# A change to a kernel

A Trainium2 kernel in raw Bass for eight cores. Each change is traced through the code before it is run; then its result is given, and at the end why.

## The inputs

From the reference program:

~~~python
D_MODEL = 1024
BATCH = 1
SEQ = 16384
DEPTH = 1
DEC_BATCH = 8
DEC_SEQ = 32
PAST_LEN = 4096
CHUNK = 64
MIX_WIDTH = D_MODEL
CONV_WIDTH = MIX_WIDTH // 2
CONV_HEADS = 8
CONV_K = 3
CONV_HIST = CONV_K - 1
POOL_WIDTH = MIX_WIDTH - CONV_WIDTH
POOL_WINDOWS = (2, 4, 8, 16)
POOL_GROUPS = len(POOL_WINDOWS)
POOL_GROUP = POOL_WIDTH // POOL_GROUPS
POOL_HIST = max(POOL_WINDOWS) - 1
IN_COLS = 3 * CONV_WIDTH + POOL_WIDTH
D_FF = 4 * D_MODEL
PLE_DIM = 256
EPS = 1e-6
kernel_name = "hybrid_conv_pool_streaming_encoder_step"
def setup_inputs(seed: int = 0) -> dict:
    key = jax.random.key(seed)
    ks = jax.random.split(key, 24)
    f32 = jnp.float32
    nrm = lambda k, s, sc: jax.random.normal(k, s, f32) * sc
    gain = lambda k, s: 1.0 + 0.05 * jax.random.normal(k, s, f32)
    return {
        "x_prompt": nrm(ks[0], (BATCH, SEQ, D_MODEL), 1.0),
        "x_sample": nrm(ks[1], (DEC_BATCH, DEC_SEQ, D_MODEL), 1.0),
        "state_conv": nrm(ks[2], (DEPTH, DEC_BATCH, CONV_HIST, CONV_WIDTH), 1.0),
        "state_pool": nrm(ks[3], (DEPTH, DEC_BATCH, POOL_HIST, POOL_WIDTH), 1.0),
        "p_prompt": nrm(ks[4], (DEPTH, BATCH, SEQ, PLE_DIM), 1.0),
        "p_sample": nrm(ks[5], (DEPTH, DEC_BATCH, DEC_SEQ, PLE_DIM), 1.0),
        "g_mix": gain(ks[6], (DEPTH, D_MODEL)),
        "w_in": nrm(ks[7], (DEPTH, D_MODEL, IN_COLS), D_MODEL ** -0.5),
        "w_conv": nrm(ks[8], (DEPTH, CONV_K, CONV_WIDTH), CONV_K ** -0.5),
        "w_pool": nrm(ks[9], (DEPTH, POOL_GROUPS, POOL_GROUP, POOL_GROUP), POOL_GROUP ** -0.5),
        "pool_scale": gain(ks[10], (DEPTH, POOL_WIDTH)),
        "w_out": nrm(ks[11], (DEPTH, MIX_WIDTH, D_MODEL), MIX_WIDTH ** -0.5),
        "g_mlp": gain(ks[12], (DEPTH, D_MODEL)),
        "w_up": nrm(ks[13], (DEPTH, D_MODEL, D_FF), D_MODEL ** -0.5),
        "w_down": nrm(ks[14], (DEPTH, D_FF, D_MODEL), D_FF ** -0.5),
        "g_ple": gain(ks[15], (DEPTH, D_MODEL)),
        "w_ple": nrm(ks[16], (DEPTH, PLE_DIM, D_MODEL), PLE_DIM ** -0.5),
        "w_ple_gate": nrm(ks[17], (DEPTH, D_MODEL, D_MODEL), D_MODEL ** -0.5),
        "g_final": gain(ks[18], (D_MODEL,)),
    }
~~~

## The kernel

This version passes the check below. Parts that the changes do not touch are left out, as marked.

~~~python
import contextlib
import numpy as np
import concourse.bass as bass
import concourse.mybir as mybir
from concourse.bass_utils import run_bass_kernel_spmd
F32 = mybir.dt.float32
BF16 = mybir.dt.bfloat16
AF = mybir.ActivationFunctionType
ALU = mybir.AluOpType
NCORES = 8
D = 1024
KD = 8
# ... lines 13 to 16 left out
NT = 5
TS = (416, 416, 416, 416, 416)
# ... lines 19 to 21 left out
TM = max(TS)
L = NT - 1
# ... lines 24 to 27 left out
NI4 = D // 256
# ... lines 29 to 44 left out
MS = (352, 352, 344, 344, 344, 344)
NM = len(MS)
MO = tuple(sum(MS[:m]) for m in range(NM + 1))
MM = max(MS)
PAIRS = NM // 2
# ... lines 50 to 52 left out
NI = {tg: m for m, tg in enumerate(NORMS)}
SECOND = {(4, 2), (1, 3), (3, 3)}
BEFORE = {m: max(i for i in range(m) if (NORMS[i] in SECOND) == (tg in SECOND)) if tg not in ((0, 0), (4, 2)) else 0 for tg, m in NI.items()}
UPS = [(p, c, h) for p in range(PAIRS) for ss in ([(0, 1), *((q,) for q in range(2, 8))] if p == 0 else [(q,) for q in range(8)])
       for h in range(2) for q in ss for c in range(4 * q, 4 * q + 4)]
# ... lines 58 to 63 stand in the diff
        self.h, self.top = h, {}
    def wait_ge(self, sem, n):
        if self.top.get(sem, 0) < n:
            self.top[sem] = n
            self.h.wait_ge(sem, n)
class Bump:
# ... lines 70 to 72 left out
    def take(self, nbytes):
        nbytes = (nbytes + 31) // 32 * 32
        o = self.p
        self.p += nbytes
        assert self.p <= self.limit, ("SBUF arena overflow", self.p, self.limit)
        return o
class Ctx:
    pass
def build_program():
# ... lines 82 to 87 left out
    def sem(name):
        return stack.enter_context(nc.semaphore(name))
    xt = [din("xt%d" % t, (128, KD * (TS[t] if t else TW0))) for t in range(NT)]
    ppt = [din("ppt%d" % t, (128, 2 * TS[t])) for t in range(NT)]
# ... lines 92 to 99 left out
    PS = [stack.enter_context(nc.psum_tensor("ps%d" % i, [128, 512], F32)) for i in range(8)]
# ... lines 101 to 103 left out
    def vbf(off, n):
        return arena[:, off // 4: off // 4 + n // 2].bitcast(BF16)
    per = Bump(0, ARENA_BYTES)
    W = [TW0] + list(TS[1:])
# ... lines 108 to 112 left out
    gcol = cst[:, 148:180].rearrange("p (g k) -> p g k", g=4)
# ... lines 114 to 123 left out
    T_o = per.take(6656 + 2 * KD * TW0)
    HA_o = (T_o + 6656, T_o)
    HZ = [vbf(HA_o[i], KD * W[i]).rearrange("p (k n) -> p k n", k=KD) for i in range(2)]
# ... lines 127 to 145 left out
    for i, c in enumerate((CP, CS)):
        c.so = vf32(so_o[i], 68).rearrange("p (c n) -> p c n", c=4)
    mix0_o = r.take(2 * KD * TM)
    MIX = [vbf(o, KD * TM).rearrange("p (k n) -> p k n", k=KD) for o in (mix0_o, mix1_o)]
    wout = vbf(r.take(16384), 8192).rearrange("p (h k n) -> p h k n", h=2, k=KD)
    q = Bump(U_o, ARENA_BYTES)
    F_o = {key: q.take(BT) for key in ((1, 0), (0, 0), (0, 1), (1, 1))}
    N_o = q.take(8192)
    NS = [vbf(N_o + 4096 * i, 2048).rearrange("p (k n) -> p k n", k=16) for i in range(2)]
    wple = vbf(q.take(4096), 2048).rearrange("p (k n) -> p k n", k=2)
    PT = [vbf(q.take(4 * TM), 2 * TM).rearrange("p (k n) -> p k n", k=2) for _ in range(2)]
    def units(off, p):
        return vbf(off, 16 * MS[2 * p]).rearrange("p (k n) -> p k n", k=16)
    def FB_(p, par, half):
        return units(F_o[par, half], p)
# ... lines 161 to 173 stand in the diff
        return xt_(t, full)[:, k, :]
    def xm(m, k):
        return X[:, k, NHALO + MO[m]:NHALO + MO[m] + MS[m]]
    def width(t, g):
        return W[t] if g == 0 else MS[t] if g == 1 else TS[t]
    def scale_at(t, g):
        if g == 0:
            return RT[2 * (t % 2)]
        if g == 1:
            return RM[t % 4]
        if g == 2:
            return RX if t == L else RT[t]
        return R3[t % 2]
    def sq_at(t, g):
        return SQB if (t, g) in SECOND else SQA
    cst_in, wpl_in, gate_in, ple_in = sem("cst_in"), sem("wpl_in"), sem("gate_in"), sem("ple_in")
    x0_in = [sem("x0_in%d" % i) for i in range(4)]
    x_in = [None] + [[sem("x%d_in%d" % (t, h)) for h in range(2)] for t in range(1, NT)]
# ... lines 192 to 198 stand in the diff
    pm_mm, o_mm, n_mm, u_mm, d_mm, g_mm = (sem(s + "_mm") for s in ("pm", "o", "n", "u", "d", "g"))
    sq0, sq0v, sq0a = sem("sq0"), sem("sq0v"), sem("sq0a")
    sq, nadd, nsum = sem("sq"), [sem("nadd0"), sem("nadd1")], sem("nsum")
    ln, scale, scale2 = sem("ln"), sem("scale"), sem("scale2")
    xg = [sem("xg%d" % t) for t in range(NT)]
    z_ev = {kind: sem("z_ev_" + kind) for kind in "uvcb"}
    tree, diff, fix, tap0, taps, acc, keep_u, keep_c, pm_ev = (
        sem(s) for s in ("tree", "diff", "fix", "tap0", "taps", "acc", "keep_u", "keep_c", "pm_ev"))
    z_ev_s = {kind: sem("zs_ev_" + kind) for kind in "uvcb"}
    tree_s, diff_s, tap0_s, taps_s, acc_s = (sem(s + "_s") for s in ("tree", "diff", "tap0", "taps", "acc"))
    so_done, so_done_s = sem("so_done"), sem("so_done_s")
    o_ev = sem("o_ev")
# ... lines 211 to 221 stand in the diff
        return [(z_ev[kind], 4 * t + c + 1)] + ([(z_ev_s[kind], c + 1)] if t == L else [])
    def tensor(h):
        pe = Seen(h)
        busy, kept, rot = [[] for _ in range(8)], {ACCB, ACCB + 1}, [0]
        def bank(name, evicted):
            while rot[0] % 8 in kept:
                rot[0] += 1
            b = rot[0] % 8
            rot[0] += 1
            for s, n in busy[b]:
                pe.wait_ge(s, n)
            busy[b] = evicted
            BANK[name] = b
            return PS[b]
        def z(t, i):
            kind, c = ZORDER[i]
            ps = bank(("z", t, kind, c), taken(kind, t, c))
            pe.wait_ge(win_in[i // 2], 16)
            for k in range(KD):
                pe.wait_ge(xg[t], k + 1 if (t, i) == (0, 0) else KD)
                m = h.matmul(ps[:, 0:W[t]], lhsT=win[:, i // 2, k, i % 2 * 128:i % 2 * 128 + 128], rhs=HZ[t % 2][:, k, 0:W[t]],
                             start=(k == 0), stop=(k == 7))
            m.then_inc(z_mm[kind], 1)
# ... lines 245 to 267 left out
        def total(t, g):
            m, n = NI[t, g], width(t, g)
            ps = bank(("n", t, g), [(y_done, 8 * t + 8)] if g == 3 else [(ln, m + 1)])
            pe.wait_ge(ones_set, 1)
            pe.wait_ge(nsum, m)
            h.matmul(ps[:, 0:n], lhsT=ones, rhs=scale_at(t, g)[:, 0:n], start=True, stop=True).then_inc(n_mm, 1)
        def up(u):
            p, c, half = UPS[u]
            m, n = 2 * p + half, 16 * p + c // 4
            ps = bank(("u", u), [(relu, u + 1)])
            pe.wait_ge(ring_in[n % 4], 16 * (n // 4 + 1))
            w = RING[n % 4].rearrange("p (k n) -> p k n", k=KD)
            for k in range(KD):
                pe.wait_ge(h_done, KD * m + k + 1)
# ... lines 282 to 296 stand in the diff
            elif j == M2:
                pe.wait_ge(ring_in[(ev + 1) % 4], 16 * (ev // 4 + 1))
                w, f = wb[:, :, 0:128], FB_(p, 1, 0)
            elif j == M6:
                pe.wait_ge(s_sum[2], 4 * p + i + 1)
                w, f = NS[1], TB(p, 2)
            elif j == M5:
                pe.wait_ge(s_sum[1], 4 * p + i + 1)
                w, f = wa[:, :, 128:256], TB(p, 1)
            elif j == M7:
                pe.wait_ge(s_sum[3], 4 * p + i + 1)
                w, f = NS[0], TB(p, 3)
            elif j == M3:
                pe.wait_ge(s_sum[4], 4 * p + i + 1)
                pe.wait_ge(f_done, UPP * (p + 1))
                w, f = wb[:, :, 0:128], FB_(p, 1, 1)
            else:
                w, f = wb[:, :, 128:256], TB(p, 4)
            for k in range(16):
                if j in (M1, M2):
                    pe.wait_ge(f_done, UI[p, 2 * k + (j == M2), 0] + 1)
                elif j != M3:
                    pe.wait_ge(t_sum[{M6: 2, M5: 1, M7: 3, M4: 4}[j]], 4 * p + k // 4 + 1)
                mm = h.matmul(ps[:, 0:n], lhsT=w[:, k, :], rhs=f[:, k, :], start=(first and k == 0), stop=(k == 15), skip_group_check=not first)
            mm.then_inc(d_mm, 1)
# ... lines 322 to 336 stand in the diff
            a = (0, 2, 4, 6)[q]
            pe.wait_ge(ones_set, 1)
# ... lines 339 to 342 left out
        def warm(k, times):
            pe.wait_ge(xg[0], k + 1)
            for _ in range(times):
                h.matmul(PS[ACCB + 1][:, 0:TS[0]], lhsT=HZ[0][:, k, 0:128], rhs=HZ[0][:, k, 0:TS[0]], start=True, stop=True)
        ps = bank(("n", 0, 0), [(ln, 1)])
        kept.add(BANK["n", 0, 0])
# ... lines 349 to 391 left out
        for p in range(PAIRS):
            for v in range(8 if p == 0 else 0, UPP):
                up(UPP * p + v)
                if p == 0 and v in (28, 42, 56):
# ... lines 396 to 408 stand in the diff
                if t >= 2 and d == 7:
                    kept.discard(BANK["n", t - 2, 3])
                if t and d == 6:
                    total(t - 1, 3)
                    kept.add(BANK["n", t - 1, 3])
        ps = bank(("n", L, 3), [])
        for k in range(KD):
            if k in (0, 1, 2, 4, 5):
                pe.wait_ge(fsq, (1, 2, 3, 0, 4, 5)[k])
            elif k == 7:
# ... lines 419 to 421 left out
            m = h.matmul(ps[:, 0:TS[L]], lhsT=ones, rhs=SQA[:, k * TM:k * TM + TS[L]], start=(k == 0), stop=(k == 7))
        m.then_inc(n_mm, 1)
    def adder(e, h, t, g, half, part):
        m, n, sqs = NI[t, g], width(t, g), sq_at(t, g)
        base = 4 * half * TM
        if part < 2:
            w = (2 * n, n)[part]
            e.wait_ge(sq, 2 * m - 1 + half)
            e.wait_ge(nadd[half], 2 * (m - 1) + part)
            h.tensor_tensor(out=sqs[:, base:base + w], in0=sqs[:, base:base + w], in1=sqs[:, base + w:base + 2 * w], op=ALU.add).then_inc(nadd[half], 1)
            return
        e.wait_ge(nadd[0], 2 * m)
        e.wait_ge(nadd[1], 2 * m)
        if g == 0 and t >= 2:
            e.wait_ge(acc, 4 * (t - 1))
        if g == 1 and t >= 4:
            e.wait_ge(h_done, KD * (t - 3))
        if g == 2:
            e.wait_ge(z_ev["b"], 4 * NT)
            e.wait_ge(z_ev_s["b"], 4)
        if g == 3 and t >= 2:
            e.wait_ge(scale, NI[t - 2, 3] + 1)
        h.tensor_tensor(out=scale_at(t, g)[:, 0:n], in0=sqs[:, 0:n], in1=sqs[:, 4 * TM:4 * TM + n], op=ALU.add).then_inc(nsum, 1)
# ... lines 445 to 461 left out
    def vector(h):
        v = Seen(h)
        def ev(t, kind, c, sample=False):
# ... lines 465 to 471 left out
            v.wait_ge(z_mm[kind], 4 * t + c + 1)
            src = ps[:, z0 - lead:z0 + N]
            if kind == "u":
                v.wait_ge(scale, t + 1)
# ... lines 476 to 492 left out
        def dif(t, c, sample=False):
# ... lines 494 to 497 left out
            h.scalar_tensor_tensor(out=C.dT[:, c, 0:n], in0=C.S[:, c % 2, 15:15 + n], scalar=1.0 / WINDOWS[c], in1=C.U[:, c, 15:15 + n],
                                   op0=ALU.mult, op1=ALU.subtract).then_inc(diff_s if sample else diff, 1)
        def tap(t, c, j, sample=False):
# ... lines 501 to 504 left out
            if j < 3:
                v.wait_ge(tap0_s if sample else tap0, b + c + 1)
                v.wait_ge(done, 2 * (b + c) + j - 1)
                h.scalar_tensor_tensor(out=ps, in0=C.hcv[:, c, j:j + n], scalar=ccol[:, 4 * j + c:4 * j + c + 1], in1=ps,
                                       op0=ALU.mult, op1=ALU.add).then_inc(done, 1)
# ... lines 510 to 513 left out
            h.tensor_tensor(out=C.acc[:, c % 2, 0:n], in0=ps, in1=RT[2 * (t % 2)][:, z0:z0 + n], op=ALU.mult).then_inc(acc_s if sample else acc, 1)
# ... lines 515 to 517 left out
        def o_add(t, d):
            v.wait_ge(o_mm, 8 * t + d + 1)
            h.tensor_tensor(out=xs(t, d), in0=xs(t, d), in1=PS[BANK["o", t, d]][:, 0:TS[t]], op=ALU.add).then_inc(o_ev, 1)
        def state_out(C, n, which, done):
            v.wait_ge(z_ev_s["c"] if C is CS else z_ev["c"], 4 if C is CS else 4 * NT)
            h.tensor_copy(out=C.so[:, :, 0:2], in_=C.hcv[:, :, n:n + 2]).then_inc(done, 1)
        def state_out2(C, n, done):
            v.wait_ge(z_ev_s["u"] if C is CS else z_ev["u"], 4 if C is CS else 4 * NT)
            v.wait_ge(done, 1)
            h.tensor_copy(out=C.so[:, :, 2:17], in_=C.U[:, :, n:n + 15]).then_inc(done, 1)
        def xh(m, k):
            p = m // 2
            v.wait_ge(scale, NI[m, 1] + 1)
            v.wait_ge(o_ev, 8 * (m if p == 0 else 3 if p == 1 else 4) + (8 if p else k + 1))
# ... lines 532 to 538 stand in the diff
            n = MS[2 * UPS[u][0]]
            v.wait_ge(u_mm, u + 1)
            v.wait_ge(f_done, u - 5)
            h.tensor_scalar_max(out=TMP[u % 6][:, 0:n], in0=PS[BANK["u", u]][:, 0:n], scalar1=0.0).then_inc(relu, 1)
        def hidden_sum(p, j, q):
            ks = slice(4 * q, 4 * q + 4)
            v.wait_ge(f_done, UPP * (p + 1) if j == 4 else UI[p, 8 * q + 7, 1] + 1)
            if j == 1:
                v.wait_ge(nsum, NI[5, 1] if p == 0 else NI[2, 2] if p == 2 else 0)
                a, b = FB_(p, 0, 1), FB_(p, 0, 0)
            elif j == 2:
                v.wait_ge(t_sum[1], 4 * p + q + 1)
                v.wait_ge(u_mm, UPP * (p + 1))
                a, b = FB_(p, 1, 1), TB(p, 1)
            elif j == 3:
                v.wait_ge(t_sum[1], 4 * p + q + 1)
                a, b = FB_(p, 1, 1), FB_(p, 0, 1)
            else:
                v.wait_ge(t_sum[2], 4 * p + q + 1)
                v.wait_ge(nsum, NI[5, 1])
# ... lines 559 to 565 stand in the diff
            if j != 3:
                v.wait_ge(ring_in[(ev + 1) % 4], 16 * (ev // 4 + 1))
            if j == 3:
# ... lines 569 to 604 stand in the diff
            ps = PS[BANK["e", t, d]][:, 0:TS[t]]
            h.tensor_tensor(out=ps if t == L and d >= 6 else TMG[q % 6], in0=ps, in1=TMG[q % 6], op=ALU.mult).then_inc(g_mul, 1)
        def y(t, k):
            v.wait_ge(scale, NI[t, 3] + 1)
            h.scalar_tensor_tensor(out=xs(t, k), in0=xs(t, k), scalar=gcol[:, 3, k:k + 1], in1=PS[BANK["n", t, 3]][:, 0:TS[t]],
                                   op0=ALU.mult, op1=ALU.mult).then_inc(y_done, 1)
        h.memset(epsb, EPS).then_inc(eps_set, 1)
        h.memset(ones, 1.0 / D).then_inc(ones_set, 1)
# ... lines 613 to 615 left out
        for q, (a, b) in enumerate(((0, 1), (2, 3), (4, 5), (6, 1))):
            if q:
                v.wait_ge(x0_in[q], 16)
                if q == 3:
                    v.wait_ge(sq0a, 1)
                h.tensor_tensor(out=SQ[:, min(a, b):max(a, b) + 1:abs(a - b), :], in0=X[:, 2 * q:2 * q + 2, 0:TW0],
                                in1=X[:, 2 * q:2 * q + 2, 0:TW0], op=ALU.mult).then_inc(sq0v, 1)
# ... lines 623 to 836 left out
        for u in range(2, 8):
            up_relu(u)
            if u >= 4:
                xh(1, u - 4)
        for k in range(4, 8):
            xh(1, k)
        for d in range(KD):
            o_add(L, d)
# ... lines 845 to 907 stand in the diff
            v.wait_ge(x_ev, 8 * L + d)
            h.tensor_tensor(out=xs(L, d), in0=xs(L, d), in1=PS[BANK["e", L, d]][:, 0:n], op=ALU.add).then_inc(x_ev, 1)
        v.wait_ge(x_ev, 8 * NT)
        v.wait_ge(nsum, NI[2, 3])
        v.wait_ge(n_mm, NI[2, 3] + 1)
        h.tensor_tensor(out=SQA[:, 7 * TM:8 * TM], in0=xs(L, 7), in1=xs(L, 7), op=ALU.mult).then_inc(fsqd, 1)
        for k in range(KD):
            y(L - 1, k)
        for k in (0, 2, 4, 6, 7):
# ... lines 917 to 919 left out
            h.scalar_tensor_tensor(out=xs(L, k), in0=xs(L, k), scalar=gcol[:, 3, k:k + 1], in1=PS[BANK["n", L, 3]][:, 0:n],
                                   op0=ALU.mult, op1=ALU.mult).then_inc(yv, 1)
    def second_half(t, ev, tap, o_add):
# ... lines 923 to 935 left out
        tap(t, 3, 2)
        tap(t, 3, 3)
# ... lines 938 to 958 stand in the diff
                a.wait_ge(x_in[t][half], 16)
                src = xt_(t, True)
            elif g == 1:
                a.wait_ge(o_ev, 8 * (0, 1, 2, 3, 4, 4)[t] + 4 * half + 4)
                src = X[:, :, NHALO + MO[t]:NHALO + MO[t + 1]]
            else:
                if g == 2:
                    a.wait_ge(d_ev, XDONE if t >= 3 else 28 if t == 0 else 56)
                    a.wait_ge(d_mm, XDONE if t >= 3 else 56)
                else:
                    a.wait_ge(x_ev, 8 * t + 4 * half + 4)
                src = xt_(t)
            a.wait_ge(nsum, BEFORE[m])
            if m == 1:
                a.wait_ge(n_mm, 1)
            out = sq_at(t, g)[:, 4 * half * TM:4 * half * TM + 4 * n].rearrange("p (k n) -> p k n", k=4)
            h.activation(out=out, in_=src[:, 4 * half:4 * half + 4, :], func=AF.Square).then_inc(sq, 1)
        def root(t, g):
            m, n = NI[t, g], width(t, g)
            dst, ps = scale_at(t, g)[:, 0:n], PS[BANK["n", t, g]][:, 0:n]
            a.wait_ge(eps_set, 1)
            a.wait_ge(n_mm, m + 1)
            h.activation(out=dst, in_=ps, func=AF.Ln, bias=epsb[:, 0:1]).then_inc(ln, 1)
            a.wait_ge(ln, m + 1)
            h.activation(out=ps if g == 3 else dst, in_=dst, func=AF.Exp, scale=-0.5).then_inc(scale, 1)
            if g == 0:
                a.wait_ge(scale, m + 1)
                if t >= 2:
                    a.wait_ge(z_ev["v"], 4 * (t - 1))
                h.activation(out=RT[2 * (t % 2) + 1][:, 0:n], in_=dst, func=AF.Square).then_inc(scale2, 1)
        def roll_u(t, c):
# ... lines 990 to 992 left out
            h.copy(out=CP.U[:, c, 0:15], in_=CP.U[:, c, TS[t]:TS[t] + 15]).then_inc(keep_u, 1)
        def roll_c(t, c):
            a.wait_ge(taps, 2 * (4 * t + c) + 2)
            h.copy(out=CP.hcv[:, c, 0:2], in_=CP.hcv[:, c, TS[t]:TS[t] + 2]).then_inc(keep_c, 1)
        def tap_0(t, c, sample=False):
# ... lines 998 to 1006 left out
            if t == 0 and c == 1:
                a.wait_ge(z_mm["u"], 1)
            h.activation(out=PS[ACCB + c % 2][:, mo:mo + n], in_=C.hcv[:, c, 0:n], func=AF.Copy,
                         scale=ccol[:, c:c + 1]).then_inc(tap0_s if sample else tap0, 1)
        def pool_mix(t, c):
            a.wait_ge(pm_mm, 4 * t + c + 1)
            a.wait_ge(o_mm, 8 * (t - 1))
            h.activation(out=MIX[t % 2][:, 4 + c, 0:TS[t]], in_=PS[BANK["pm", t, c]][:, 0:TS[t]], func=AF.Copy,
                         scale=ccol[:, 12 + c:13 + c]).then_inc(pm_ev, 1)
        def hidden(u):
            p, c, half = UPS[u]
            n = MS[2 * p]
            a.wait_ge(relu, u + 1)
            if u < 8:
                a.wait_ge(diff, 4 * NT)
                a.wait_ge(o_mm, 8 * L)
            else:
                a.wait_ge(o_mm, 8 * NT)
# ... lines 1025 to 1048 stand in the diff
        roll_u(0, 3)
        roll_c(0, 1)
        root(1, 0)
# ... lines 1052 to 1059 left out
        pool_mix(0, 3)
        roll_u(1, 1)
        roll_u(1, 2)
# ... lines 1063 to 1073 stand in the diff
        roll_u(1, 3)
        squares(3, 0, 1)
        tap_0(1, 2)
        root(2, 0)
        roll_c(1, 2)
# ... lines 1079 to 1093 stand in the diff
            squares(*((4, 0) if t == 2 else (0, 1)), 0)
            roll_u(t, 1)
            squares(*((4, 0) if t == 2 else (0, 1)), 1)
# ... lines 1097 to 1101 left out
            if t == 3:
                roll_c(t, 0)
                squares(1, 1, 0)
                squares(1, 1, 1)
                roll_c(t, 1)
                roll_u(t, 3)
                squares(2, 1, 0)
# ... lines 1109 to 1138 left out
        root(2, 1)
        for p in range(PAIRS):
            for v in range(8 if p == 0 else 0, UPP):
                hidden(UPP * p + v)
                if p == 0 and v in (12, 26, 40):
                    for half in range(2):
                        squares({12: 3, 26: 4, 40: 5}[v], 1, half)
                if p == 0 and v in (30, 44, 58):
                    root({30: 3, 44: 4, 58: 5}[v], 1)
                if p == 2 and v in (6, 20, 34):
                    for half in range(2):
# ... lines 1150 to 1173 stand in the diff
        n = TS[L]
        def final_square(k):
            a.wait_ge(x_ev, 8 * L + k + 1)
            a.wait_ge(nsum, NI[2, 3])
            h.activation(out=SQA[:, k * TM:k * TM + n], in_=xs(L, k), func=AF.Square).then_inc(fsq, 1)
        def final_g(k):
            a.wait_ge(x_ev, 8 * L + k + 1)
            a.wait_ge(fsq, 5 if k == 5 else 2 if k == 1 else 0)
# ... lines 1182 to 1191 stand in the diff
        final_g(5)
        rt, ps = R3[L % 2], PS[BANK["n", L, 3]][:, 0:n]
        a.wait_ge(n_mm, len(NORMS) + 1)
        a.wait_ge(scale, NI[2, 3] + 1)
        h.activation(out=rt[:, 0:n], in_=ps, func=AF.Ln, bias=epsb[:, 0:1]).then_inc(ln, 1)
        a.wait_ge(ln, len(NORMS) + 1)
        h.activation(out=ps, in_=rt[:, 0:n], func=AF.Exp, scale=-0.5).then_inc(fin_ps, 1)
        a.wait_ge(fin_ps, 1)
        h.activation(out=rt[:, 0:n], in_=rt[:, 0:n], func=AF.Exp, scale=-0.5).then_inc(fin_sb, 1)
    def gpsimd(h):
        p = Seen(h)
        loaded = [0]
        def load_win(i):
            h.dma_start(out=win[:, i, :, :], in_=w_in[i].rearrange("p (k n) -> p k n", k=KD)).then_inc(win_in[i], 16)
        def load(count=1):
            for n in range(loaded[0], loaded[0] + count):
                p_, i = divmod(n, 16)
                if n < 4:
                    p.wait_ge(z_mm["u"], 4 * NT)
                    if n >= 1:
                        p.wait_ge(z_mm["v"], 4 * L + (2 if n == 1 else 4))
                        p.wait_ge(z_mm["c"], 4 * L + (4 if n == 3 else 2))
                    if n >= 2:
                        p.wait_ge(z_mm["b"], 4 * L + (4 if n == 3 else 2))
                else:
                    was, j = divmod(n - 4, 16)
# ... lines 1218 to 1233 stand in the diff
        def repair(c, j):
            tmp = CP.S[:, 1 - c % 2, 15:31]
            if j == 0:
                p.wait_ge(cst_in, 16)
                p.wait_ge(tree, tree_at(c, c) + 1)
                h.tensor_tensor(out=tmp, in0=CP.S[:, c % 2, 15:31], in1=invc[:, c, :], op=ALU.mult).then_inc(fix, 1)
# ... lines 1240 to 1243 left out
        def g_add(t, d):
            q = 8 * t + d
            p.wait_ge(g_mul, q + 1)
            h.tensor_tensor(out=xs(t, d), in0=xs(t, d), in1=TMG[q % 6], op=ALU.add).then_inc(x_ev, 1)
        def norm_adds(t, g, *parts):
            for half, part in parts:
                adder(p, h, t, g, half, part)
        for i in range(8):
# ... lines 1252 to 1257 stand in the diff
        add(0, 0, 0)
        repair(0, 0)
# ... lines 1260 to 1313 left out
        p.wait_ge(o_mm, 8 * NT)
        h.dma_start(out=wple, in_=w_ple.rearrange("p (k n) -> p k n", k=2)).then_inc(ple_in, 16)
        load_p(0)
        load_p(1)
# ... lines 1318 to 1323 left out
        load(2)
        norm_adds(1, 2, *ALLP)
# ... lines 1326 to 1333 stand in the diff
                norm_adds(3, 2, (0, 1), (1, 1), (0, 2))
                for d in range(1, 4):
                    g_add(0, d)
                norm_adds(4, 2, (0, 1), (1, 1), (0, 2))
            else:
                g_add(t, 0)
                norm_adds(t - 1, 3, (1, 0))
                g_add(t, 1)
# ... lines 1342 to 1349 stand in the diff
                g_add(t, 5)
                norm_adds(t, 3, (0, 1))
                g_add(t, 6)
                g_add(t, 7)
        n = TS[L]
        def square(k, done):
            h.tensor_tensor(out=SQA[:, k * TM:k * TM + n], in0=xs(L, k), in1=xs(L, k), op=ALU.mult).then_inc(done, 1)
        p.wait_ge(nsum, NI[2, 3])
        p.wait_ge(x_ev, 8 * L + 4)
# ... lines 1359 to 1361 left out
        p.wait_ge(x_ev, 8 * L + 7)
        square(6, fsqp)
        for i, k in enumerate((1, 3, 5)):
            p.wait_ge(ya, i + 1)
            p.wait_ge(fin_sb, 1)
            h.tensor_tensor(out=xs(L, k), in0=xs(L, k), in1=R3[L % 2][:, 0:n], op=ALU.mult).then_inc(yp, 1)
    def sync(h):
        s = Seen(h)
# ... lines 1370 to 1379 stand in the diff
                s.wait_ge(x_in[t - 1][1], 16)
            for f in range(2):
                h.dma_start(out=xt_(t)[:, 4 * f:4 * f + 4, :],
                            in_=xt[t][:, 4 * f * TS[t]:(4 * f + 4) * TS[t]].rearrange("p (k n) -> p k n", k=4)).then_inc(x_in[t][f], 16)
# ... lines 1384 to 1387 left out
        for t in range(L):
            for k in range(0, KD, 2):
                s.wait_ge(y_done, 8 * t + k + 2)
                h.dma_start(out=yt[t][:, k * TS[t]:(k + 2) * TS[t]].rearrange("p (k n) -> p k n", k=2), in_=xt_(t)[:, k:k + 2, :]).then_inc(stored, 16)
        n = TS[L]
        for k in (0, 2, 1, 4, 6, 3, 7, 5):
# ... lines 1394 to 1397 left out
            h.dma_start(out=yt[L][:, k * n:(k + 1) * n], in_=xs(L, k)).then_inc(stored, 16)
# ... lines 1399 to 1461 left out
~~~

## The check

Each version is built for the chip and then run in the instruction-level simulator with its race detector on. The run must end, and the outputs must be finite and agree with the reference within bounds. A version can fail by a data race, a semaphore race, a deadlock, NaN or inf, wrong values, a read of memory that it has not written, or a refusal by the build. The simulator fills memory that was never written with NaN and refuses most reads of bytes that still belong to an earlier tile.

## Change 1, to the kernel above

~~~diff
--- before.py
+++ after.py
@@ -58,6 +58,10 @@
 UI = {u: i for i, u in enumerate(UPS)}
 UPP = len(UPS) // PAIRS
 M1, M2, M6, M5, M7, M3, M4 = range(7)
+DORD = [(i, j) for i in range(D // 256) for j in range(7)]
+DORD.remove((1, M1))
+DORD.insert(2, (1, M1))
+DI = {ij: n for n, ij in enumerate(DORD)}
 XDONE = 28 * PAIRS
 class Seen:
     def __init__(self, h):
@@ -161,13 +165,15 @@
     def TB(p, j):
         return FB_(p, 0, 1) if j == 3 else units(T_o + BT * {2: 0, 1: 1, 4: 2}[j], p)
     g = Bump(U_o, U_o + 4 * BT)
-    HG = [vbf(o, KD * TM).rearrange("p (k n) -> p k n", k=KD) for o in (N_o, T_o, T_o + 6656, g.take(2 * KD * TM), g.take(2 * KD * TM))]
+    HG = [vbf(o, KD * TM).rearrange("p (k n) -> p k n", k=KD) for o in (T_o, T_o + 6656, N_o, g.take(2 * KD * TM), g.take(2 * KD * TM))]
     SQA = vf32(SQ_o, KD * TM)
     SQ = SQA[:, 0:7 * TW0].rearrange("p (k n) -> p k n", k=7)
     SQB = vf32(g.take(KD * TM * 4), KD * TM)
     TMG = [vf32(g.take(TM * 4), TM) for _ in range(6)]
     RX = vf32(g.take(TM * 4), TM)
     R3 = [vf32(g.take(TM * 4), TM) for _ in range(2)]
+    PT += [vbf(g.take(4 * TM), 2 * TM).rearrange("p (k n) -> p k n", k=2) for _ in range(2)]
+    PT.append(PT[0])
     def xt_(t, full=False):
         return X[:, :, 0 if full and t == 0 else NHALO + OFF[t]:NHALO + OFF[t] + TS[t]]
     def xs(t, k, full=False):
@@ -192,7 +198,7 @@
     win_in = [sem("win_in%d" % i) for i in range(8)]
     wout_in = [sem("wout_in%d" % i) for i in range(2)]
     ring_in = [sem("ring_in%d" % i) for i in range(4)]
-    p_in = [sem("p_in%d" % i) for i in range(2)]
+    p_in = [sem("p_in%d" % t) for t in range(NT)]
     stored = sem("stored")
     eps_set, ones_set, hist_set = sem("eps_set"), sem("ones_set"), sem("hist_set")
     z_mm = {kind: sem("z_mm_" + kind) for kind in "uvcb"}
@@ -211,11 +217,13 @@
     h_done, relu, f_done, d_ev = sem("h_done"), sem("relu"), sem("f_done"), sem("d_ev")
     t_sum = [None] + [sem("t_sum%d" % j) for j in range(1, 5)]
     s_sum = [None] + [sem("s_sum%d" % j) for j in range(1, 5)]
-    g_sc, g_sig, g_mul, x_ev = sem("g_sc"), sem("g_sig"), sem("g_mul"), sem("x_ev")
+    gh_done, g_sig, g_mul, x_ev = sem("gh_done"), sem("g_sig"), sem("g_mul"), sem("x_ev")
     y_sc, y_done = sem("y_sc"), sem("y_done")
     fsq, fsqp, fsqd, exp_table, fin_ps, fin_sb = (sem(s) for s in ("fsq", "fsqp", "fsqd", "exp_table", "fin_ps", "fin_sb"))
     yv, yp, ya = sem("yv"), sem("yp"), sem("ya")
     BANK = {}
+    def nth(p, i, j):
+        return 28 * p + DI[i, j] + 1
     def tree_at(c, k):
         return c * (c + 1) // 2 + k
     def taken(kind, t, c):
@@ -282,15 +290,15 @@
                 mm = h.matmul(ps[:, 0:MS[m]], lhsT=w[:, k, c % 4 * 128:c % 4 * 128 + 128], rhs=hm(m)[:, k, :], start=(k == 0), stop=(k == 7))
             mm.then_inc(u_mm, 1)
         def product(p, i, j):
-            at, n, ev = 28 * p + 7 * i, MS[2 * p], 16 * p + 8 + 2 * i
+            n, ev = MS[2 * p], 16 * p + 8 + 2 * i
             wa, wb = RING[ev % 4].rearrange("p (k n) -> p k n", k=16), RING[(ev + 1) % 4].rearrange("p (k n) -> p k n", k=16)
             which = {M1: "b", M6: "b", M7: "b", M4: "b", M2: "a", M5: "c", M3: "c"}[j]
             first = j in (M1, M2, M5)
             if first:
-                ps = bank((which, p, i), [(d_ev, at + {"b": M4, "a": M2, "c": M3}[which] + 1)])
+                ps = bank((which, p, i), [(d_ev, nth(p, i, {"b": M4, "a": M2, "c": M3}[which]))])
             else:
                 ps = PS[BANK[which, p, i]]
-                pe.wait_ge(d_ev, at + {M6: M1, M7: M6, M4: M7, M3: M5}[j] + 1)
+                pe.wait_ge(d_ev, nth(p, i, {M6: M1, M7: M6, M4: M7, M3: M5}[j]))
             if j == M1:
                 pe.wait_ge(ring_in[ev % 4], 16 * (ev // 4 + 1))
                 w, f = wa[:, :, 0:128], FB_(p, 0, 0)
@@ -322,15 +330,15 @@
         def embed(t, d):
             ps = bank(("e", t, d), [(x_ev if t == L and d >= 6 else g_mul, 8 * t + d + 1)])
             pe.wait_ge(ple_in, 16)
-            pe.wait_ge(p_in[t % 2], 16 * (t // 2 + 1))
+            pe.wait_ge(p_in[t], 16)
             for k in range(2):
-                m = h.matmul(ps[:, 0:TS[t]], lhsT=wple[:, k, d * 128:(d + 1) * 128], rhs=PT[t % 2][:, k, 0:TS[t]], start=(k == 0), stop=(k == 1))
+                m = h.matmul(ps[:, 0:TS[t]], lhsT=wple[:, k, d * 128:(d + 1) * 128], rhs=PT[t][:, k, 0:TS[t]], start=(k == 0), stop=(k == 1))
         def gate(t, d):
             embed(t, d)
-            ps = bank(("g", t, d), [(g_sc, 8 * t + d + 1)])
+            ps = bank(("g", t, d), [(g_sig, 8 * t + d + 1)])
             pe.wait_ge(gate_in, 16)
             for k in range(KD):
-                pe.wait_ge(xg[t], KD + k + 1)
+                pe.wait_ge(gh_done, KD * t + k + 1)
                 m = h.matmul(ps[:, 0:TS[t]], lhsT=wgate[:, k, d * 128:(d + 1) * 128], rhs=HG[t][:, k, :], start=(k == 0), stop=(k == 7))
             m.then_inc(g_mm, 1)
         def quarter(ps, q):
@@ -396,13 +404,12 @@
                     total({28: 3, 42: 4, 56: 5}[v], 1)
                 if p == 2 and v in (22, 36, 50):
                     total({22: 0, 36: 1, 50: 2}[v], 2)
-            for i in range(NI4):
-                for j in range(7):
-                    product(p, i, j)
+            for i, j in DORD:
+                product(p, i, j)
         for t in range(NT):
             for d in range(KD):
                 gate(t, d)
-                if (t, d) == (0, 7):
+                if (t, d) == (0, 6):
                     total(3, 2)
                 if (t, d) == (1, 1):
                     total(4, 2)
@@ -532,7 +539,7 @@
             if p == 0:
                 v.wait_ge(z_mm["b"], 4 * (L + m))
             else:
-                v.wait_ge(d_mm, 28 * (p - 1) + 7 * 3 + M6 + 1)
+                v.wait_ge(d_mm, nth(p - 1, NI4 - 1, M6))
             h.scalar_tensor_tensor(out=hm(m)[:, k, :], in0=xm(m, k), scalar=gcol[:, 1, k:k + 1], in1=RM[m % 4][:, 0:MS[m]],
                                    op0=ALU.mult, op1=ALU.mult).then_inc(h_done, 1)
         def up_relu(u):
@@ -559,7 +566,8 @@
                 a, b = FB_(p, 1, 0), TB(p, 2)
             h.tensor_tensor(out=TB(p, j)[:, ks, :], in0=a[:, ks, :], in1=b[:, ks, :], op=ALU.subtract).then_inc(t_sum[j], 1)
         def weight_sum(p, i, j):
-            at, ev, n = 28 * p + 7 * i, 16 * p + 8 + 2 * i, 4 * p + i
+            ev, n = 16 * p + 8 + 2 * i, 4 * p + i
+            was = (p, i - 1) if i else (p - 1, NI4 - 1)
             wa, wb = RING[ev % 4].rearrange("p (k n) -> p k n", k=16), RING[(ev + 1) % 4].rearrange("p (k n) -> p k n", k=16)
             a11, a21, a12, a22 = wa[:, :, 0:128], wa[:, :, 128:256], wb[:, :, 0:128], wb[:, :, 128:256]
             v.wait_ge(ring_in[ev % 4], 16 * (ev // 4 + 1))
@@ -569,36 +577,35 @@
                 if n == 0:
                     v.wait_ge(o_mm, 8 * NT)
                 else:
-                    v.wait_ge(d_mm, at - 7 + M7 + 1)
+                    v.wait_ge(d_mm, nth(*was, M7))
                 out, a, b = NS[0], a11, a21
             elif j == 2:
                 if n:
-                    v.wait_ge(d_mm, at - 7 + M6 + 1)
+                    v.wait_ge(d_mm, nth(*was, M6))
                 v.wait_ge(s_sum[3], n + 1)
                 out, a, b = NS[1], a22, NS[0]
             elif j == 1:
                 out, a, b = a21, a21, a22
             else:
                 v.wait_ge(s_sum[2], n + 1)
-                v.wait_ge(d_mm, at + M2 + 1)
+                v.wait_ge(d_mm, nth(p, i, M2))
                 out, a, b = a12, a12, NS[1]
             h.tensor_tensor(out=out, in0=a, in1=b, op=ALU.add if j == 1 else ALU.subtract).then_inc(s_sum[j], 1)
         def d_add(p, i, j):
-            at, n = 28 * p + 7 * i, MS[2 * p]
-            v.wait_ge(d_mm, at + j + 1)
+            n = MS[2 * p]
+            v.wait_ge(d_mm, nth(p, i, j))
             v.wait_ge(o_ev, 8 * NT)
             if j in (M2, M7, M3):
-                v.wait_ge(d_ev, at + {M2: M1, M7: M5, M3: M6}[j] + 1)
+                v.wait_ge(d_ev, nth(p, i, {M2: M1, M7: M5, M3: M6}[j]))
             x = xm(2 * p + (j in (M6, M5, M7, M3)), 2 * i + (j in (M5, M7, M4)))
             ps = PS[BANK[{M2: "a", M5: "c", M3: "c"}.get(j, "b"), p, i]][:, 0:n]
             h.tensor_tensor(out=x, in0=x, in1=ps, op=ALU.add).then_inc(d_ev, 1)
-        def g_scale(t, d):
-            q = 8 * t + d
-            v.wait_ge(g_mm, q + 1)
+        def gh(t, k):
             v.wait_ge(scale, NI[t, 2] + 1)
-            v.wait_ge(x_ev, q - 5)
-            v.wait_ge(d_ev, XDONE)
-            h.tensor_tensor(out=TMG[q % 6], in0=PS[BANK["g", t, d]][:, 0:TS[t]], in1=scale_at(t, 2)[:, 0:TS[t]], op=ALU.mult).then_inc(g_sc, 1)
+            v.wait_ge(d_ev, XDONE if t >= 3 else 28 if t == 0 else 56)
+            v.wait_ge(d_mm, nth(PAIRS - 1, NI4 - 1, (M6, M5, M7, M4, M4)[t]))
+            h.scalar_tensor_tensor(out=HG[t][:, k, :], in0=xs(t, k), scalar=gcol[:, 2, k:k + 1], in1=scale_at(t, 2)[:, 0:TS[t]],
+                                   op0=ALU.mult, op1=ALU.mult).then_inc(gh_done, 1)
         def g_prod(t, d):
             q = 8 * t + d
             v.wait_ge(g_sig, q + 1)
@@ -845,63 +852,61 @@
         for p in range(PAIRS):
             for u in range(8 if p == 0 else 0, UPP):
                 up_relu(UPP * p + u)
-                if u in (46, 47, 48):
-                    weight_sum(p, 0, 49 - u)
-                if u >= 56 and u % 2:
-                    q = (u - 57) // 2
-                    if q < 3:
-                        hidden_sum(p, 1, q)
-                        hidden_sum(p, 3, q)
+                if u == 58:
+                    weight_sum(p, 0, 3)
+                if u in (57, 59, 60):
+                    hidden_sum(p, 1, {57: 0, 59: 1, 60: 2}[u])
+                    hidden_sum(p, 3, {57: 0, 59: 1, 60: 2}[u])
+                if u == 62:
+                    weight_sum(p, 0, 2)
+            for q in range(3):
+                hidden_sum(p, 2, q)
             hidden_sum(p, 1, 3)
-            for q in range(4):
-                hidden_sum(p, 2, q)
-            hidden_sum(p, 3, 3)
-            for i in range(NI4):
-                last_step = i == NI4 - 1
-                d_add(p, i, M1)
-                if i == 0:
-                    for q in range(4):
-                        hidden_sum(p, 4, q)
-                d_add(p, i, M2)
-                weight_sum(p, i, 4)
-                d_add(p, i, M6)
-                if last_step and p + 1 < PAIRS:
-                    for k in range(2):
-                        xh(2 * p + 2, k)
-                d_add(p, i, M5)
-                if last_step and p + 1 < PAIRS:
-                    for k in range(2, 6):
-                        xh(2 * p + 2, k)
-                d_add(p, i, M7)
-                if not last_step:
+            hidden_sum(p, 2, 3)
+            last_pair = p + 1 == PAIRS
+            for i, j in DORD:
+                d_add(p, i, j)
+                if (i, j) == (0, M1):
+                    hidden_sum(p, 3, 3)
+                    weight_sum(p, 0, 1)
+                if (i, j) == (0, M2):
+                    weight_sum(p, 0, 4)
+                    hidden_sum(p, 4, 0)
+                if (i, j) == (1, M1):
+                    hidden_sum(p, 4, 1)
+                if (i, j) == (0, M6):
+                    hidden_sum(p, 4, 2)
+                if (i, j) == (0, M5):
+                    hidden_sum(p, 4, 3)
+                if i and j == M2:
+                    weight_sum(p, i, 4)
+                if i < NI4 - 1 and j == M7:
                     weight_sum(p, i + 1, 3)
                     weight_sum(p, i + 1, 2)
-                elif p + 1 < PAIRS:
-                    xh(2 * p + 2, 6)
-                    xh(2 * p + 2, 7)
-                    xh(2 * p + 3, 0)
-                d_add(p, i, M3)
-                if not last_step:
+                if i < NI4 - 1 and j == M3:
                     weight_sum(p, i + 1, 1)
-                elif p + 1 < PAIRS:
-                    for k in range(1, 5):
-                        xh(2 * p + 3, k)
-                d_add(p, i, M4)
-                if last_step and p + 1 < PAIRS:
-                    for k in range(5, 8):
-                        xh(2 * p + 3, k)
+                if i == NI4 - 1 and j in (M6, M5, M7, M3, M4):
+                    for q in {M6: range(3), M5: range(3, 7), M7: range(7, 10), M3: range(10, 13), M4: range(13, 16)}[j]:
+                        if last_pair:
+                            gh(q // 8, q % 8)
+                        else:
+                            xh(2 * p + 2 + q // 8, q % 8)
         for t in range(NT):
             for d in range(KD):
-                g_scale(t, d)
-                if t == 0 and d in (2, 3):
-                    adder(v, h, 3, 2, d - 2, 0)
+                if t in (1, 2) and d >= 2:
+                    gh(t + 2, d - 2)
+                if t == 0:
+                    gh(2, d)
+                if t >= 2:
+                    y(t - 2, d)
+                g_prod(t, d)
+                if t == 0 and d in (1, 2):
+                    adder(v, h, 3, 2, d - 1, 0)
                 if t == 0 and d in (5, 6):
                     adder(v, h, 4, 2, d - 5, 0)
-                if d:
-                    g_prod(t, d - 1)
-                if t >= 2:
-                    y(t - 2, d)
-            g_prod(t, 7)
+            if t in (1, 2):
+                gh(t + 2, 6)
+                gh(t + 2, 7)
         n = TS[L]
         for d in (6, 7):
             v.wait_ge(g_mul, 8 * L + d + 1)
@@ -938,21 +943,15 @@
         ev(t, "b", 3)
     def scalar(h):
         a = Seen(h)
-        def times_g(t, g, k):
-            full = g == 0
-            if full:
-                if t:
-                    a.wait_ge(x_in[t][k // 4], 16)
-                else:
-                    a.wait_ge(x0_in[k // 2], 16)
-                if t >= 2:
-                    a.wait_ge(z_mm["b"], 4 * (t - 1))
-            else:
-                a.wait_ge(d_ev, XDONE if t >= 3 else 28 if t == 0 else 56)
-                a.wait_ge(d_mm, XDONE if t >= 3 else XDONE - 7 + M7 + 1)
+        def times_g(t, k):
+            if t:
+                a.wait_ge(x_in[t][k // 4], 16)
+            else:
+                a.wait_ge(x0_in[k // 2], 16)
+            if t >= 2:
+                a.wait_ge(z_mm["b"], 4 * (t - 1))
             a.wait_ge(cst_in, 16)
-            n = W[t] if full else TS[t]
-            h.activation(out=(HZ[t % 2] if full else HG[t])[:, k, 0:n], in_=xs(t, k, full), func=AF.Copy, scale=gcol[:, g, k:k + 1]).then_inc(xg[t], 1)
+            h.activation(out=HZ[t % 2][:, k, 0:W[t]], in_=xs(t, k, True), func=AF.Copy, scale=gcol[:, 0, k:k + 1]).then_inc(xg[t], 1)
         def squares(t, g, half):
             m, n = NI[t, g], width(t, g)
             if g == 0:
@@ -1025,24 +1024,26 @@
             h.activation(out=FB_(p, c % 2, half)[:, c // 2, :], in_=TMP[u % 6][:, 0:n], func=AF.Square).then_inc(f_done, 1)
         def sigmoid(t, d):
             q = 8 * t + d
-            a.wait_ge(g_sc, q + 1)
-            h.activation(out=TMG[q % 6], in_=TMG[q % 6], func=AF.Sigmoid).then_inc(g_sig, 1)
+            a.wait_ge(g_mm, q + 1)
+            a.wait_ge(x_ev, q - 5)
+            a.wait_ge(d_ev, XDONE)
+            h.activation(out=TMG[q % 6], in_=PS[BANK["g", t, d]][:, 0:TS[t]], func=AF.Sigmoid).then_inc(g_sig, 1)
         a.wait_ge(eps_set, 1)
         h.activation(out=RT[3][:, 0:1], in_=epsb[:, 0:1], func=AF.Exp)
         a.wait_ge(x0_in[0], 16)
         h.activation(out=SQ[:, 0:2, :], in_=X[:, 0:2, 0:TW0], func=AF.Square).then_inc(sq0, 1)
         for k in range(KD):
-            times_g(0, 0, k)
+            times_g(0, k)
         root(0, 0)
         roll_u(0, 0)
         squares(1, 0, 0)
         for k in range(4):
-            times_g(1, 0, k)
+            times_g(1, k)
         roll_u(0, 1)
         tap_0(0, 0)
         squares(1, 0, 1)
         for k in range(4, 8):
-            times_g(1, 0, k)
+            times_g(1, k)
         tap_0(0, 1)
         roll_u(0, 2)
         roll_c(0, 0)
@@ -1063,11 +1064,11 @@
         squares(2, 0, 0)
         tap_0(1, 0)
         for k in range(3):
-            times_g(2, 0, k)
+            times_g(2, k)
         squares(2, 0, 1)
         tap_0(1, 1)
         for k in range(3, 8):
-            times_g(2, 0, k)
+            times_g(2, k)
         roll_c(1, 0)
         roll_c(1, 1)
         squares(3, 0, 0)
@@ -1079,15 +1080,15 @@
         tap_0(1, 3)
         for t in (2, 3):
             for k in range(3):
-                times_g(t + 1, 0, k)
+                times_g(t + 1, k)
             pool_mix(t - 1, 0)
             for k in range(3, 5):
-                times_g(t + 1, 0, k)
+                times_g(t + 1, k)
             pool_mix(t - 1, 1)
             for k in range(5, 7):
-                times_g(t + 1, 0, k)
+                times_g(t + 1, k)
             pool_mix(t - 1, 2)
-            times_g(t + 1, 0, 7)
+            times_g(t + 1, 7)
             pool_mix(t - 1, 3)
             roll_c(t - 1, 3)
             roll_u(t, 0)
@@ -1150,24 +1151,20 @@
                         squares({6: 0, 20: 1, 34: 2}[v], 2, half)
                 if p == 2 and v in (24, 38, 52):
                     root({24: 0, 38: 1, 52: 2}[v], 2)
-        for t in range(3):
-            for k in range(KD):
-                times_g(t, 2, k)
         for half in range(2):
             squares(3, 2, half)
-        for t in range(NT):
+        for t in range(L):
             for d in range(KD):
                 sigmoid(t, d)
                 if t == 0 and d in (2, 3):
                     squares(4, 2, d - 2)
-                if t in (0, 2):
-                    times_g({0: 3, 2: 4}[t], 2, d)
-                if (t, d) == (1, 2):
+                if (t, d) == (0, 7):
                     root(3, 2)
+                if (t, d) == (1, 7):
                     root(4, 2)
                 if t and d == 1:
                     squares(t - 1, 3, 1)
-                if t < L and d == 6:
+                if d == 6:
                     squares(t, 3, 0)
                 if t and d == 7:
                     root(t - 1, 3)
@@ -1182,10 +1179,18 @@
             if k == 3:
                 a.wait_ge(fsqp, 1)
             h.activation(out=xs(L, k), in_=xs(L, k), func=AF.Copy, scale=gcol[:, 3, k:k + 1]).then_inc(ya, 1)
-        final_square(0)
-        final_square(1)
-        final_g(1)
-        final_square(2)
+        for d in range(KD):
+            sigmoid(L, d)
+            if d == 1:
+                squares(L - 1, 3, 1)
+            if d == 4:
+                final_square(0)
+            if d == 5:
+                final_square(1)
+                final_g(1)
+            if d == 6:
+                final_square(2)
+        root(L - 1, 3)
         final_g(3)
         final_square(4)
         final_square(5)
@@ -1218,16 +1223,18 @@
                     if j < 8:
                         p.wait_ge(u_mm, UI[was, 4 * j + 3, 1] + 1)
                     else:
-                        p.wait_ge(d_mm, 28 * was + 7 * ((j - 8) // 2) + (M4 if j % 2 else M5) + 1)
+                        p.wait_ge(d_mm, nth(was, (j - 8) // 2, M4 if j % 2 else M5))
                 src = w_up[i] if i < 8 else w_down[(i - 8) // 2, i % 2]
                 h.dma_start(out=RING[n % 4], in_=src).then_inc(ring_in[n % 4], 16)
             loaded[0] += count
         def load_p(t):
             if t < 2:
                 p.wait_ge(o_mm, 8 * NT)
-            else:
-                p.wait_ge(g_mm, 8 * (t - 1))
-            h.dma_start(out=PT[t % 2][:, :, 0:TS[t]], in_=ppt[t].rearrange("p (k n) -> p k n", k=2)).then_inc(p_in[t % 2], 16)
+            elif t < L:
+                p.wait_ge(d_ev, XDONE)
+            else:
+                p.wait_ge(g_mm, 8)
+            h.dma_start(out=PT[t][:, :, 0:TS[t]], in_=ppt[t].rearrange("p (k n) -> p k n", k=2)).then_inc(p_in[t], 16)
         def add(t, c, k, sample=False):
             if (c, k) in (TREE_S_ON_POOL if sample else TREE_ON_POOL[t]):
                 tree_add(p, h, t, c, k, sample)
@@ -1252,6 +1259,10 @@
             if i == 0:
                 p.wait_ge(x0_in[0], 16)
             load_win(i)
+            if i in (2, 3):
+                f = i - 2
+                h.dma_start(out=xt_(1)[:, 4 * f:4 * f + 4, :],
+                            in_=xt[1][:, 4 * f * TS[1]:(4 * f + 4) * TS[1]].rearrange("p (k n) -> p k n", k=4)).then_inc(x_in[1][f], 16)
         h.dma_start(out=wpl, in_=w_pool.rearrange("p (g n) -> p g n", g=4)).then_inc(wpl_in, 16)
         for i in range(2):
             h.dma_start(out=wout[:, i, :, :], in_=w_out[i].rearrange("p (k n) -> p k n", k=KD)).then_inc(wout_in[i], 16)
@@ -1326,8 +1337,10 @@
         load()
         norm_adds(2, 2, *ALLP)
         load(8)
-        p.wait_ge(d_mm, 28 * 2 + 7 * 2 + M4 + 1)
+        p.wait_ge(d_mm, nth(PAIRS - 1, 2, M4))
         h.dma_start(out=wgate, in_=w_gate.rearrange("p (k n) -> p k n", k=KD)).then_inc(gate_in, 16)
+        load_p(2)
+        load_p(3)
         for t in range(NT):
             if t == 0:
                 g_add(0, 0)
@@ -1342,8 +1355,8 @@
                 norm_adds(t - 1, 3, (1, 1), (0, 2))
                 g_add(t, 2)
                 g_add(t, 3)
-            if 1 <= t < L:
-                load_p(t + 1)
+            if t == 1:
+                load_p(L)
             if t < L:
                 g_add(t, 4)
                 norm_adds(t, 3, (0, 0))
@@ -1370,10 +1383,8 @@
         h.dma_start(out=cst, in_=cstd).then_inc(cst_in, 16)
         for q in range(4):
             h.dma_start(out=X[:, 2 * q:2 * q + 2, 0:TW0], in_=xt[0][:, 2 * q * TW0:(2 * q + 2) * TW0].rearrange("p (k n) -> p k n", k=2)).then_inc(x0_in[q], 16)
-        for t in range(1, NT):
-            if t == 1:
-                s.wait_ge(win_in[1], 16)
-            elif t == 2:
+        for t in range(2, NT):
+            if t == 2:
                 s.wait_ge(wout_in[0], 16)
             else:
                 s.wait_ge(x_in[t - 1][0], 16)
~~~

### Trace

1. The hunks, in order.
 - `DORD`/`DI`: product order changes so that (1, M1) sits at index 2.
 - `HG` list is permuted: HG[0]=T_o, HG[1]=T_o+6656, HG[2]=N_o, and HG[3], HG[4] come from `g`. `PT` gains two buffers from `g`, and PT[4]=PT[0].
 - `p_in` becomes one semaphore per t. `g_sc` is replaced by `gh_done`. `nth` is added.
 - `product`, `weight_sum` and `d_add` use `nth`. `embed` and `gate` use PT[t], `g_sig` and `gh_done`.
 - `total(3, 2)` moves to (0,6).
 - Vector: `g_scale` goes, `gh` is added, and the product-phase order changes.
 - Scalar: `times_g` keeps only g==0; sigmoid reads PSUM; the roots move; the last tile is interleaved with the final squares.
 - Gpsimd: `load_p`, x tile 1 loads, and wgate wait. Sync: x tile 1 loads removed.

2. DORD by hand: the list starts (0,M1),(0,M2),(0,M6),... with M1=0, M2=1, M6=2, M5=3, M7=4, M3=5, M4=6. After the removal and insert(2) it reads (0,M1),(0,M2),(1,M1),(0,M6),(0,M5),(0,M7),(0,M3),(0,M4),(1,M2),(1,M6),... Positions 14 to 27 are unchanged for i=2,3. `nth(p,i,j)` counts d_mm and d_ev in this order, and both tensor and vector walk DORD, so the counts match.

3. Can the tensor engine stall in this order? (1,M1) takes bank ("b",1). It needs ring_in[ev%4] with ev=16p+10, so n=10. Its branch reads wa[:, :, 0:128], which is a11, and FB_(p,0,0). Ring slot 10%4=2 was last loaded with n=6, an up block, and its load waits `u_mm >= UI[was,4*j+3,1]+1`; that count belongs to the up phase. Slot 2 therefore comes free before the products. `load` n=10 divides as n-4=6, j=6<8, so it is satisfied before any product.
 The load of n=16p+12 has j=8 and waits nth(p,0,M5); n=13 waits nth(p,0,M4). Those come after (1,M1) and need nothing from it except order. Load 14 waits nth(p,1,M5) and load 15 nth(p,1,M4). The pairing by j%2 means wa of step i is freed by M5 and wb by M4.

4. Does M5 remain the last reader of wa for i=0? wa's readers are M1 (a11), M5 (a21 after sum1), and weight sums 3 and 1. M5 waits s_sum[1]. Weight_sum 3 reads a11 and a21 earlier; M5 is at index 4. The wa readers are complete by nth=5. For i=1, M1 precedes M5 too. This closes.

5. NS buffers: weight_sum(p,0,3) writes NS[0] and waits `nth(p-1,3,M7)`. weight_sum 2 writes NS[1], waiting M6 of the previous and s_sum[3]. weight_sum 4 for i=0 reads NS[1] and writes a12, after d_mm nth(p,i,M2), while M2 reads wb[0:128]=a12. In the vector order, (0,M2) d_add is followed by weight_sum 4, then hidden_sum(4,0), and M3 waits s_sum[4]. For i=1, weight_sum(1,3) at (0,M7) writes NS[0] after d_mm nth(0,M7), the reader of NS[0]. weight_sum(1,2) overwrites NS[1] after M6 at index 3. weight_sum(0,4) read NS[1] on the same vector engine earlier, and weight_sum(1,2)'s wait on s_sum[3], which weight_sum(1,3) raises after that read, covers it. weight_sum(1,1) follows (0,M3) and overwrites a21; M5 alone reads it, and sum 3 precedes it, covered by the same wait. M1 reads only a11. The (0,3) sum occurs at u==58 with ring 16p+8 loaded; its load waits u_mm of up block j=4. This closes.

6. Hidden sums: at u=57, q=0 needs f_done UI[p,7,1]+1. The order within an 8-block puts half 0 before half 1; a block of q' holds 8 ups, so UI[p,7,1] is the end of block 1, local 15. Sum (1,2) needs UI c=23 half 1, local 47. j=1 writes TB(p,1)=T_o+BT, while xh in T_o regions may still be read by ups. `hm` is in left-out lines, so its place cannot be settled, but the old code wrote TB(p,1) and TB(p,3) at u=57, 59 and 61 with the same waits, three ups apart at most. Now the third is at u=60 rather than 61. Those waits are not u_mm based: for j==1 only f_done and nsum appear. u=60 is earlier by one up while q=0 stays at 57, so the earliest write in TB(p,1) is unmoved. j=3 writes FB_(p,0,1) in place, reads FB_(p,1,1) and waits t_sum[1].
 j=2 waits u_mm UPP*(p+1) and t_sum[1] q+1, in order 0,1,2, then (1,3), then (2,3). hidden_sum(p,1,3) needs f_done UI[p,31,1]+1, which is the final up. hidden_sum(p,2,2) overwrites TB(p,2)=T_o, and u_mm full covers the hm reads.

7. Does M7 or M6 read before sums? hidden_sum(p,3,3) comes after d_add(0,M1), and M7 waits t_sum[3] 4p+4. M1 reads FB_(p,0,0), untouched. M2 reads FB_(p,1,0). hidden_sum(4) writes TB(p,4) from FB_(p,1,0) and TB(p,2). M4 waits t_sum[4]; the sums end after d_add(0,M5), and d_add(0,M5) needs matmul M5 at index 4, whose waits are s_sum[1] and t_sum[1]. M7 at index 5 waits d_ev of (0,M6). No cycle appears. d_add(1,M1) at index 2 needs the third product, whose bank is a fresh rotation; bank waits are d_ev of earlier groups, relu or, at (0,M1) of pair 0, the ln of total(5,1). Seven groups fit: per i there are three banks, with six usable. By then the (0,"b") and (0,"a") and (1,"b") banks are open, later "c". BANK is keyed per i, so accumulation in different banks stays separate. For i=1 the rotation takes a1, c1 after c0, six banks; i=2's b follows, reusing b0, which waits d_ev nth(p,0,M4), index 7, passed before index 14.

8. xh at the end of a pair: after d_add(3,M6), `range(3)` of xh waits d_mm nth(p-1,3,M6). It writes hm(m), and overwriting T_o holds for TB(p,2), which M6 reads. The old code put k 0..1 after M6, 2..5 after M5, 6..7 and m+3's k=0 after M7, then 1..4, then 5..7. Now q=0..2 after M6, 3..6 after M5, 7..9 after M7 (so m+3's k=0,1), 10..12 after M3, 13..15 after M4. TB regions: TB(p,2)=T_o, TB(p,1)=T_o+BT, TB(p,4)=T_o+2BT, with BT at least 16·352·2=11264 bytes. The layout of `hm` and `BT` is in lines left out. M6 is the only wait on all of these, and the vector queue places each after a d_add that already saw its d_mm count.

9. Space: from `g`, 6656·2 + 13312 + 6·1664 + 1664 + 2·1664 + 2·1664 = 44928 bytes. With BT = 32·352 = 11264 (the size a 16-unit half needs), 4·BT = 45056. The sum fits by 128 bytes.

10. Who orders the new PT[2], PT[3]? They lie at offsets 41600 to 44928, inside F_o[1,1], which M3 reads. `load_p(2)` waits d_ev XDONE = 84, after every d_mm. PT[4]=PT[0] is loaded after `g_mm >= 8`, past the last embed of tile 0. Both close.

11. `gh`: HG[0] and HG[1] over T_o wait M6 and M5; HG[2] over NS waits M7; HG[3] and HG[4] wait M4 and XDONE. gate(t,0) waits all eight gh_done before any g_add(t,·) rewrites X. The vector order emits t=0,1, then 2 in trip t=0, 3 in trip 1, 4 in trip 2, so the counts are in order.

12. Sigmoid reads PSUM after g_mm, and `x_ev, q - 5` frees TMG. The gate bank is freed by g_sig, its new reader. That closes.

13. Do the moved roots still release their banks in time? `total(t, g)` for g=2 takes a bank released by `(ln, m + 1)`. total(3,2) follows gate(0,6); root(3,2) follows sigmoid(0,7), which needs no matmul past gate(0,7), two banks later. Good.
 total(4,2) still follows gate(1,1), and no `kept.add` goes with it, since line 409 follows it at once. root(4,2) now follows sigmoid(1,7), where before it followed sigmoid(1,2). Sigmoid(1,7) waits `g_mm >= 16`, that is gate(1,7).

14. Count the banks after total(4,2) takes bank b. gate(1,2) takes two (embed and gate), gate(1,3) two, gate(1,4) two, embed(1,5) one: seven. With all eight banks in rotation, the eighth allocation, the gate bank of (1,5), is b again. Any bank in `kept` brings it sooner. There `for s, n in busy[b]: pe.wait_ge(s, n)` asks `ln >= NI[4, 2] + 1`.

15. Can another increment satisfy that? ln is incremented once per root, and `root` waits `n_mm, m + 1` and then `ln, m + 1`, so roots run in NORMS order and ln stands at NI[4,2] after root(3,2). The next ln increment is root(4,2)'s own. The scalar queue reaches it only after sigmoid(1,5), (1,6) and (1,7). Sigmoid(1,5) waits g_mm 14, whose matmuls come after the stalled bank wait. Tensor waits for scalar and scalar for tensor: a closed cycle. The old order had root(4,2) after sigmoid(1,2), whose gate lies before the reuse.

16. The remaining places, briefly: x tile 1 now loads from gpsimd on the same x_in semaphores, once each. The final interleave runs sigmoid(L,·) in the same relative order with squares(3,3,1) at d==1 and root(3,3) after. No earlier stop appears.

17. Forecast: the reuse of total(4,2)'s bank during gate(1,5) stops the tensor engine on every schedule, since the bank rotation is static and the queues are in order as issued. Nothing printed fails before it, so a hang is expected.

Verdict before the run: it deadlocks (chance of passing: 4 in 100).

### Result

The version deadlocked.

~~~text
DeadlockException: Deadlock detected!
simulate(): machine quiescent with 5 timeline(s) still parked — deadlock:
  Core 0: ACT waits for PE, PE waits for ACT.
  Core 0: ACT is stuck at I-6651 (EventSemaphore, just before kernel.py:1030): g_mm (Sem148) is 13 and must be >= 14. PE I-4848 (Matmult, kernel.py:342) would add 1, but comes 8 instructions after I-4840, where PE is stuck; 26 more instructions would add to it.
  Core 0: PE is stuck at I-4840 (EventSemaphore, just before kernel.py:342): ln (Sem156) is 15 and must be >= 16. ACT I-6662 (Activation, kernel.py:980) would add 1, but comes 11 instructions after I-6651, where ACT is stuck; 5 more instructions would add to it.
  Core 0: SP is stuck at I-5239 (EventSemaphore, just before kernel.py:1402): y_done (Sem206) is 0 and must be >= 2. DVE I-8537 (TensorScalarPtr, kernel.py:616) would add 1, but comes 11 instructions after I-8526, where DVE is stuck; 31 more instructions would add to it.
  Core 0: DVE is stuck at I-8526 (EventSemaphore, just before kernel.py:613): g_sig (Sem202) is 13 and must be >= 14. ACT I-6652 (Activation, kernel.py:1030) would add 1, but comes 1 instruction after I-6651, where ACT is stuck; 26 more instructions would add to it.
  Core 0: PL is stuck at I-5761 (EventSemaphore, just before kernel.py:438): sq (Sem152) is 32 and must be >= 33. ACT I-6658 (Activation, kernel.py:974) would add 1, but comes 7 instructions after I-6651, where ACT is stuck; 5 more instructions would add to it.
~~~

## Trying a fix

Steps 13 to 15 found this fault. PE needs `ln` 16 (NI[4, 2] is 15) before the gate bank of (1, 5); ACT holds `root(4, 2)` behind `sigmoid(1, 5)`, which needs `g_mm` 14 and sees 13. The condition `(t, d) == (1, 7)` set it off.

~~~diff
--- before.py
+++ after.py
@@ -1161,5 +1161,5 @@
                 if (t, d) == (0, 7):
                     root(3, 2)
-                if (t, d) == (1, 7):
+                if (t, d) == (1, 2):
                     root(4, 2)
                 if t and d == 1:
~~~

`root(4, 2)` waits for `total(4, 2)`, issued after gate (1, 1), and now stands behind `sigmoid(1, 2)`, whose gate lies before the reuse, so it raises `ln` to 16 before ACT waits for gate (1, 5). `root(3, 2)` still precedes it, `root(0, 3)` still follows, so the counts keep their order. No space changes. The remaining risk is a fault hidden later: the `gh` fills, the last tile's interleave, or a race that the stop kept from being reported. The printed waits for these close. Chance of passing: 85 in 100.

The patched version passed the check.

The run confirms that `root(4, 2)` at (1, 2) closes the cycle and that no hidden fault showed; the patched version was not run on a chip. It is a cure: the root again depends only on work ahead of the bank's reuse. It gives up the later place of this one root; `root(3, 2)` keeps its new one. By the bank count, placing `root(4, 2)` after `sigmoid(1, 3)` or `sigmoid(1, 4)` would also do.

## Why change 1 failed

The deciding rule comes from the code: `bank` makes PE wait for the old holder's evacuation, so that evacuation may not depend on a matmul issued after the wait. Before the change, the root's place after `sigmoid(1, 2)` protected the same `total` line.

The Trainium skill's page "Debugging Trainium Hangs" lists unsatisfiable semaphore waits as a cause of hangs, and its PSUM page calls the ScalarE queue strict FIFO, so a chip would hang too (not run).

The trace in hindsight. Step 15 decided it, with the eight-bank count of step 14.

False: step 7, "with six usable" and "i=2's b follows, reusing b0". No printed line changes `kept` between the products and `gate(1, 5)`, and with six the stall would come at `gate(1, 4)` with `g_mm` 12; eight rotate, so b0 returns at c of i=2. Step 6, "a block of q' holds 8 ups": the first block of p = 0 is `(0, 1)`, 16 ups; local 15 still holds. Step 6 also, "three ups apart at most": the old places u = 57, 59 and 61 span four ups; nothing rested on it. Step 8, "M6 is the only wait": `xh` also waits `scale` and `o_ev`.

The message settles that eight banks rotate. Steps 6 and 8 rested on the left-out `hm`, step 9 on a guessed `BT`; the patched version keeps those lines and passed.

To carry over. When an evacuation or a bank's taking is moved, count the bank allocations between the bank's taking and its next reuse, and check that the evacuation depends on no matmul issued after the wait for that reuse, the reusing matmul included.
